# A change to a kernel

A Trainium2 kernel in Tile. Each change is traced through the code before it is run; then its result is given, and at the end why.

## The inputs

From the reference program:

~~~python
D_MODEL = 1024
BATCH = 1
SEQ = 1024
DEPTH = 1
HEAD_DIM = 64
RET_HEADS = 8
ATTN_HEADS = 8
ATTN_KV_HEADS = 2
ATTN_GROUP = ATTN_HEADS // ATTN_KV_HEADS
RET_WIDTH = RET_HEADS * HEAD_DIM
ATTN_WIDTH = ATTN_HEADS * HEAD_DIM
KV_WIDTH = ATTN_KV_HEADS * HEAD_DIM
MIX_WIDTH = RET_WIDTH + ATTN_WIDTH
IN_PROJ_WIDTH = 4 * RET_WIDTH + ATTN_WIDTH + 2 * KV_WIDTH
CHUNK = 128
WINDOW = 128
BLOCK = 128
PLE_DIM = 256
FFN_HIDDEN = ((8 * D_MODEL + 767) // 768) * 256
ALPHA = (2.0 * DEPTH) ** 0.25
BETA = (8.0 * DEPTH) ** -0.25
LN_EPS = 1e-5
GN_EPS = 1e-5
NEG_INF = -1e30
kernel_name = "hybrid_retention_swa_deepnorm_encoder"
_drawn_inputs = setup_inputs
def setup_inputs(seed: int = 0) -> dict:
    key = jax.random.key(seed)
    ks = jax.random.split(key, 18)
    nrm = lambda k, shape, scale: jax.random.normal(k, shape, jnp.float32) * scale
    base_log2 = -5.0 - jnp.arange(RET_HEADS, dtype=jnp.float32)
    return {
        "x": nrm(ks[0], (BATCH, SEQ, D_MODEL), 1.0),
        "p": nrm(ks[1], (DEPTH, BATCH, SEQ, PLE_DIM), 1.0),
        "w_in": nrm(ks[2], (DEPTH, D_MODEL, IN_PROJ_WIDTH), D_MODEL ** -0.5),
        "ret_decay_fwd": base_log2[None] + nrm(ks[3], (DEPTH, RET_HEADS), 0.1),
        "ret_decay_bwd": base_log2[None] + nrm(ks[4], (DEPTH, RET_HEADS), 0.1),
        "ret_gn_gain": 1.0 + nrm(ks[5], (DEPTH, RET_WIDTH), 0.02),
        "attn_sink": nrm(ks[6], (DEPTH, ATTN_HEADS), 0.5),
        "w_out": nrm(ks[7], (DEPTH, MIX_WIDTH, D_MODEL), BETA * MIX_WIDTH ** -0.5),
        "ln1_gain": 1.0 + nrm(ks[8], (DEPTH, D_MODEL), 0.02),
        "ln1_bias": nrm(ks[9], (DEPTH, D_MODEL), 0.02),
        "w_ffn_gate": nrm(ks[10], (DEPTH, D_MODEL, FFN_HIDDEN), D_MODEL ** -0.5),
        "w_ffn_up": nrm(ks[11], (DEPTH, D_MODEL, FFN_HIDDEN), D_MODEL ** -0.5),
        "w_ffn_down": nrm(ks[12], (DEPTH, FFN_HIDDEN, D_MODEL), BETA * FFN_HIDDEN ** -0.5),
        "w_ple_proj": nrm(ks[13], (DEPTH, PLE_DIM, D_MODEL), BETA * PLE_DIM ** -0.5),
        "w_ple_gate": nrm(ks[14], (DEPTH, D_MODEL, D_MODEL), D_MODEL ** -0.5),
        "ln2_gain": 1.0 + nrm(ks[15], (DEPTH, D_MODEL), 0.02),
        "ln2_bias": nrm(ks[16], (DEPTH, D_MODEL), 0.02),
    }
def setup_inputs(seed=0):
    import zlib
    import numpy as np
    out = dict(_drawn_inputs(seed))
    spreads = {}
    factors = {'ret_gn_gain': 8.0,
     'attn_sink': 8.0,
     'ln1_gain': 2.96,
     'ln1_bias': 2.809,
     'ln2_gain': 2.864,
     'ln2_bias': 2.858}
    for name, (base, spread) in spreads.items():
        noise = np.random.default_rng([zlib.crc32(name.encode()), seed]).standard_normal(out[name].shape)
        drawn = base * np.exp(spread * noise) if base else spread * noise
        out[name] = __import__('jax').numpy.asarray(drawn.astype(out[name].dtype))
    for name, factor in factors.items():
        out[name] = (out[name] * factor).astype(out[name].dtype)
    return out
~~~

## The kernel

This version passes the check below. Parts that the changes do not touch are left out, as marked.

~~~python
import concourse.bass as bass
import concourse.tile as tile
from concourse import mybir
F32 = mybir.dt.float32
F32R = mybir.dt.float32r
AF = mybir.ActivationFunctionType
ALU = mybir.AluOpType
AX = mybir.AxisListType
PSUM = bass.MemoryType.PSUM
P = 128
S = 1024
D = 1024
KT = D // P
NT = S // P
HF = 512
NPAIR = 4
HID = 2816
NHID = HID // P
# ... lines 19 to 28 left out
C_W = 902
C_MF, C_MB = 902, 1030
def layer(tc, xT, xn, w_first, w_mt, w_rv, w_out, w_pg, w_pe, pT, w_gu, w_dn,
          consts, dec_b, dec_c, sink, gng, lnp, out):
    nc = tc.nc
    act, dve, pool, pe, sp = nc.scalar, nc.vector, nc.gpsimd, nc.tensor, nc.sync
# ... lines 35 to 37 left out
    cp = ent(tc.tile_pool(name="cp", bufs=1))
    ps = ent(tc.tile_pool(name="ps", bufs=2, space=PSUM))
    cstack = ent(contextlib.ExitStack())
    big = cstack.enter_context(tc.tile_pool(name="big", bufs=1))
    wp = cstack.enter_context(tc.tile_pool(name="wp", bufs=4))
    uid = [0]
    def nm(s):
        uid[0] += 1
        return f"{s}{uid[0]}"
    def bank(tag, shape=(P, HF)):
        tag = ROLE[tag]
        return ps.tile(list(shape), F32, tag=tag, bufs=NB[tag], name=nm("b" + tag))
    NB = {"mm": 2, "s": 2, "t": 2, "o": 2}
    ROLE = {t: t for t in NB}
    def split(raw, hi, lo):
        act.activation(hi, raw, AF.Copy)
        dve.tensor_tensor(lo, raw, hi.bitcast(F32), ALU.subtract)
    recent = [None]
    def mm3(o, lh, ll, rh, rl, start, stop):
        pe.matmul(o, lh, rh, start=start, stop=False)
        pe.matmul(o, lh, rl, start=False, stop=False)
# ... lines 59 to 63 left out
    last = {}
    def cmm(key, *args, **kw):
        ins = pe.matmul(*args, **kw)
        if key in last:
            tc.add_manual_dep(ins.ins, last[key], mybir.DependencyInfo(
                mybir.DependencyClass.NoSync, mybir.DependencyReason.DATA), reason="accumulation order")
        last[key] = ins.ins.name
    def rawt(w):
        return wp.tile([P, w], F32, tag="raw", bufs=2, name=nm("raw"))
# ... lines 73 to 88 left out
    def a_tile(shape, name, tag=None, dt=F32):
        turnA[0] += tag is None
        return big.tile(list(shape), dt, tag=tag or f"A{turnA[0] % 2}", bufs=4, name=nm(name))
    def big16(shape=(P, 2, 2, S)):
        return big.tile(list(shape), F32R, tag="H", bufs=4, name=nm("H"))
    bp = cstack.enter_context(contextlib.ExitStack())
    bpool = bp.enter_context(tc.tile_pool(name="bp", bufs=1))
    def bt(shape, tag, bufs=None, dt=F32):
# ... lines 97 to 100 left out
    for _ in range(WARM):
# ... lines 102 to 110 left out
        for kt in range(KT):
# ... lines 112 to 144 left out
    cst = cp.tile([P, C_W], F32, name="cst")
# ... lines 146 to 220 left out
    later, side, ticks = [], [], [0]
    def take(k):
        for _ in range(min(k, len(queue))):
# ... lines 224 to 229 left out
    def mtile(idx, evac):
        hold = {}
        def load():
            hold["w"] = unit2(w_mt[idx])
# ... lines 234 to 243 left out
    def enqueue(tiles):
        def both(f, g):
            f()
            g()
        for f in tiles[0][0]:
            f()
        for n, (_, steps) in enumerate(tiles):
# ... lines 251 to 255 left out
    spare = [bt([P, S], "states")]
# ... lines 257 to 265 left out
    def proj_rv():
        wr = []
        def load(kt):
            r = rawt(HF)
            sp.dma_start(r, w_rv[kt])
            t = a_tile([P, 2, HF], "A", "A1" if kt < 4 else "A0", F32R) if kt < 6 else \
                bt([P, 2, HF], ("pt", "qq")[kt - 6], dt=F32R)
            split(r, t[:, 0, :], t[:, 1, :])
            wr.append(t)
# ... lines 275 to 307 left out
    class Retention:
# ... lines 309 to 356 left out
        def scores(self, hh):
            pt = self.pt[hh] = bt([P, 2, 4, P], "pt")
            dq = self.dq[hh]
            bb = [bank("s", (P, 4, P)) for _ in range(2)]
# ... lines 361 to 408 left out
    class Attention:
# ... lines 410 to 412 left out
        def scores(self, n):
# ... lines 414 to 418 left out
            lo, hi = span(n)
# ... lines 420 to 441 left out
        def turn(self, n):
            assert n in self.ready
            lo, hi = span(n)
# ... lines 445 to 452 left out
        def values(self, n):
            hh, j = divmod(n, 4)
            lo, hi = span(n)
# ... lines 456 to 465 left out
    dr = ent(tc.tile_pool(name="dr", bufs=1, space=bass.MemoryType.DRAM))
# ... lines 467 to 470 left out
    def put(x, o, dst):
        behind(act.activation(o[:, 0, :], x, AF.Copy))
        behind(dve.tensor_tensor(o[:, 1, :], x, o[:, 0, :].bitcast(F32), ALU.subtract))
        sp.dma_start(dst, o.bitcast(F32))
    def presplit_small(n, o, start):
        hold = []
        def load():
            r = rawt(2 * HF)
            hold.append(r)
            if n < 2:
                for j in range(4):
                    sp.dma_start(r[:, j * 2 * P:(j + 1) * 2 * P], pT[4 * n + j])
            else:
                sp.dma_start(r, w_pe[n - 2])
# ... lines 485 to 487 left out
    def presplit_out(kt, ops, start, gap, raws=()):
        hold = []
        def load():
            for j in range(2):
                r = raws[j] if j < len(raws) else rawt(2 * HF)
                sp.dma_start(r, w_out[kt + 4 * j])
                hold.extend([r[:, :HF], r[:, HF:]])
# ... lines 495 to 502 left out
    def presplit_gate():
        first, other = ([a_tile([P, 2, HF], "pre", t) for _ in range(2)] for t in ("A1", "A0"))
        ops = [a_tile([P, 2, HF], "pro", "A1", F32R) for _ in range(2)]
        n = [0]
        def load(k):
            for j in range(2):
                sp.dma_start((other if k == 1 else first)[j], w_pg[j, k])
        def steps(k):
            raw = other if k == 1 else first
            (a11, a21), (a12, a22) = ([raw[j][:, i, :] for i in range(2)] for j in range(2))
            def s(p, x, *sums):
                def f():
                    for a in sums:
                        behind(dve.tensor_tensor(*a))
                    put(x, ops[n[0] % 2], pgd[p - 1, k])
                    n[0] += 1
                return f
# ... lines 520 to 527 left out
        at = [2 + 3.4 * k for k in range(12)] + [55 + 2.5 * k for k in range(2)] + [60 + 2.2 * k for k in range(7)] + \
            [75 + 2.3 * k for k in range(9)]
        return [(ticks[0] + t, f) for t, f in zip(at, k0 + k1 + k2 + k3, strict=True)]
    def pair_of(f, g):
        def both():
            f()
            g()
        return both
    ys = [None] * 8
    def ytile(k):
        if ys[k] is None:
            ys[k] = a_tile([P, S], "y", "A0" if k < 4 else "A1")
        return ys[k]
    def project(i):
        hold = {}
        def get(k):
            if k not in hold:
                if k == 0:
                    hold[k] = bt([P, S], "rk", 2)
                elif k == 1:
                    hold[k] = [None, None]
                else:
                    hold[k] = [bt([P, S], "aq", 3, F32R) if (i, j) != (1, 0) else spare[1] for j in range(2)]
                if len(hold) == 3:
                    pairs.append((hold[0], hold[1], hold[2]))
            return hold[k]
        def rq_half(h):
            get(1)[h] = bt([P, 2, HF], f"rq{h}")
            return get(1)[h]
        return [mtile(3 * i - 2, lambda b, h: ev_rk(b, get(0), h)),
                mtile(3 * i - 1, lambda b, h: ev_rq(b, rq_half(h))),
                mtile(3 * i, lambda b, h: ev_aq(b, get(2), h, i))]
# ... lines 560 to 567 left out
    def run(steps, total):
        shares = steps.count(None)
        done = n = 0
        for f in steps:
            if f is None:
# ... lines 573 to 578 left out
    with tc.manual_schedule(engines={mybir.EngineType.PE}):
        enqueue([mtile(0, ev_av), proj_rv(), *project(1), *project(2), *project(3), gate(0), gate(1), gate(2), gate(3)])
        spare.append(bt([P, S], "aq", 3, F32R))
        twin = lambda t: t.rearrange("p (a b) -> p a b", a=2)
        ops = [twin(spare[1]), a_tile([P, 2, HF], "pro", "A0", F32R)]
        side.extend(presplit_out(0, ops, 17.5, 4))
        side.extend(presplit_out(1, ops, 44, 4, spare[:1]))
# ... lines 586 to 591 left out
        assert not side and not later
        y0 = ytile(0)
        side.extend(presplit_gate())
# ... lines 595 to 597 left out
        Q, X = (lambda q: (r.scores, q)), (lambda q: (r.turn, q))
        Y, E = (lambda q: (r.out, q)), (lambda q: (r.evict, q))
        run([K(0), F, K(1), F, F, (r.kv,), Q(0), F, (r.scan,), F, F, F, Y(0), E(0), Q(1),
             F, M(0), (decay_q, 1), F, (decay_k, 1, 0), Y(1), X(0), E(1), (decay_k, 1, 1), F, F], 48)
        V = []
        for i in range(1, NPAIR):
            assert i == 1 or not side, len(side)
# ... lines 605 to 607 left out
            if i == 2:
                late = [ytile(6), ytile(7)]
                op = twin(late[1].bitcast(F32R))
                side.extend(presplit_out(2, [op], 2, 3.5, late[:1]))
                side.extend(presplit_small(0, op, 30) + presplit_small(1, op, 38))
            elif i == 3:
                op = twin(bt([P, S], "aq", 3, F32R))
                side.extend(presplit_out(3, [op], 4, 3.5, [bt([P, S], "rk", 2)]))
                side.extend(presplit_small(2, op, 32) + presplit_small(3, op, 40))
            G = [(f, i + 1, *x) for f, x in ((decay_q, ()), (decay_k, (0,)), (decay_k, (1,)))] if i + 1 < NPAIR else \
                [(lambda: None,)] * 3
            run([*V, K(0), M1, F, K(1), sco(0), F, (r.kv,), Q(0), F, sco(1), X1, F, trn(0), sco(2), (r.scan,), F, trn(1),
                 sco(3), F, val(0), val(1), F, trn(2), sco(4), F, trn(3), sco(5), F,
                 Y(0), E(0), val(2), val(3), Q(1), F, G[0], trn(4), sco(6), M(0), F, G[1], trn(5), sco(7), F,
# ... lines 622 to 625 left out
    cpool = cstack.enter_context(tc.tile_pool(name="cpool", bufs=1, reuse_waits="tile"))
    def ct(shape, tag, bufs=None, dt=F32):
        return cpool.tile(list(shape), dt, tag=tag, bufs=bufs, name=nm(tag))
    ROLE.update(mm="t", t="mm")
# ... lines 630 to 632 left out
    ytmp = [ct([P, HF], "sg", 2) for _ in range(2)]
    def mm3c(o, lh, ll, rh, rl, start, stop):
        pe.matmul(o, lh, rh, start=start, stop=False, skip_group_check=True)
        pe.matmul(o, lh, rl, start=False, stop=False, skip_group_check=True)
        pe.matmul(o, ll, rh, start=False, stop=stop, skip_group_check=True)
    nstream = [0]
    fetched = []
    def stream(src):
        nstream[0] += 1
        t = wp.tile([P, 2, HF], F32R, tag="w", bufs=4, name=nm("w")) if nstream[0] % 2 else ct([P, 2, HF], "u", 4, F32R)
        sp.dma_start(t.bitcast(F32), src)
        fetched.append(t)
    def operands(k):
        return [fetched.pop(0) for _ in range(k)]
    sets = {"a": ("mm", "mm", "s", "s"), "b": ("t", "t", "o", "o")}
    def four(k):
        return [bank(t) for t in sets[k]]
    def product(p, banks, first, stat, side=(), outer=False):
        w = operands(4)
        for kt in range(4 if outer else 0):
# ... lines 653 to 655 left out
            if kt < len(side):
                side[kt]()
        for k in range(0 if outer else 4):
# ... lines 659 to 661 left out
            if k < len(side):
                side[k]()
# ... lines 664 to 667 left out
        for kt in range(4):
            stream(wod[p - 1, kt])
    def big_op():
        return big16((P, 2, 4, HF))
    def halfop(t, kt, x):
        split(x, t[:, 0, kt, :], t[:, 1, kt, :])
    out_w(1)
    out_w(2)
    a11, a12, s1o, s2o = (big_op() for _ in range(4))
    yx = [r[:, i, :] for r in (ct([P, 2, HF], "ln", 2) for _ in range(2)) for i in range(2)]
    for kt in range(4):
        halfop(a11, kt, A(1, 1, kt))
    for kt in range(4):
        halfop(a12, kt, A(1, 2, kt))
    for kt in range(4):
        dve.tensor_tensor(yx[kt], A(2, 1, kt), A(2, 2, kt), ALU.subtract)
        halfop(s1o, kt, yx[kt])
        dve.tensor_tensor(yx[kt], yx[kt], A(1, 1, kt), ALU.subtract)
        halfop(s2o, kt, yx[kt])
    s4o, s3o, a22 = (ct([P, 2, 4, HF], t, dt=F32R) for t in ("h0a", "h2", "h3"))
    for kt in range(4):
# ... lines 689 to 691 left out
    for kt in range(4):
        dve.tensor_tensor(ytmp[kt % 2], A(1, 1, kt), A(2, 1, kt), ALU.subtract)
        halfop(s3o, kt, ytmp[kt % 2])
    accs = [None] * NT
    stts = [ct([P, 16], "stt", 8) for _ in range(NT)]
    def half(t, h):
        return accs[t][:, halves[h]]
    def load_x(t):
        accs[t] = a_tile([P, D], "acc")
        for h in range(2):
            sp.dma_start(half(t, h), xn[t, h])
# ... lines 703 to 706 left out
    def halfsum(t, h):
        act.activation(ct([P, HF], "sg", 2), half(t, h), AF.Copy, accum_out=stts[t][:, h:h + 1])
    def ln1_stats(t):
        stt = stts[t]
        dve.tensor_scalar(stt[:, 12:13], stt[:, 0:1], stt[:, 1:2], -1.0 / D, ALU.add, ALU.mult)
        for h in range(2):
            act.activation(ct([P, HF], "sg", 2), half(t, h), AF.Square, bias=stt[:, 12:13], accum_out=stt[:, 2 + h:3 + h])
    def ln1_var(t):
# ... lines 715 to 717 left out
        pool.tensor_tensor(stt[:, 15:16], stt[:, 14:15], cst[:, C_MH:C_MH + 1], ALU.pow)
# ... lines 719 to 736 left out
    def load_ln(k):
        r = []
        for j in range(2):
            g = ct([P, D], "ln", 2)
            sp.dma_start(g, lnp[2 * k + j].partition_broadcast(P))
            r.append(g)
        return r
    HB = {}
    def hslot(i, j):
        HB[i, j] = ct([P, 2, 4, HF], ("h0a", "h0b", "h2", "h3")[2 * j + i], dt=F32R)
    def to_hT(t, tags="to"):
        tt = slice((t % 4) * P, (t % 4 + 1) * P)
        for q in range(2):
            hh = HB[q, t // 4]
            tb = bank(tags[q], (P, 4, P))
# ... lines 752 to 754 left out
            act.activation(hh[:, 0, :, tt], tb, AF.Copy)
            dve.tensor_tensor(hh[:, 1, :, tt], tb, hh[:, 0, :, tt].bitcast(F32), ALU.subtract)
    def times_alpha(t):
        act.activation(accs[t], accs[t], AF.Copy, scale=ALPHA)
    X = four("a")
    product(1, X, True, a11)
    part = ct([P, 8, HF], "h0b")
    s1, nu = [part[:, k, :] for k in range(4)], [part[:, 4 + k, :] for k in range(4)]
    for k in range(4):
        act.activation(s1[k], X[k], AF.Copy)
    out_w(6)
    product(2, X, False, a12)
    c11 = [r[:, i * HF:(i + 1) * HF] for r in (rawt(2 * HF), rawt(2 * HF)) for i in range(2)]
    for k in range(4):
        act.activation(c11[k], X[k], AF.Copy)
# ... lines 770 to 772 left out
    Z = four("b")
    product(6, Z, True, s2o)
    for k in range(4):
        dve.scalar_tensor_tensor(nu[k], Z[k], -1.0, s1[k], ALU.mult, ALU.subtract)
    for k in range(4):
        scaled_x(4 + k, 0, s1[k])
        scaled_x(4 + k, 1, s1[k], ALU.subtract)
# ... lines 780 to 782 left out
    X = four("a")
# ... lines 784 to 786 left out
    for k in range(4):
        scaled_x(k, 0, c11[k])
# ... lines 789 to 799 left out
    def side7(k):
        to_hT(k, ("mm", "s"))
        if k:
            halfsum(3 + k, 1)
        dve.tensor_tensor(half(4 + k, 1), half(4 + k, 1), Z[k], ALU.subtract)
        if k == 0:
            ln1_end(3)
        elif k == 1:
            ln1_scale(3)
    product(7, Z, False, s3o, [lambda k=k: side7(k) for k in range(4)])
    halfsum(7, 1)
    product(4, Z, False, a22)
    ln1_steps(range(4, NT), 0, Z, lambda t: times_alpha(t - 4))
# ... lines 813 to 815 left out
    ad = dr.tile([NHID // 2, 4, P, 2, HF], F32, name="ad")
    TT = {}
    arena8 = big16((P, 8, 2, HF // 2)).bitcast(F32).rearrange("p a b c -> p a (b c)")
    def t_sums():
        for n in (1, 2, 3):
            TT[n] = big16((P, 2, 4, HF))
        hi = lambda i, j, c: HB[i, j][:, 0, c, :].bitcast(F32)
        lo = lambda i, j, c: HB[i, j][:, 1, c, :].bitcast(F32)
        hold = {}
        def both(x, left, right, c):
            dve.tensor_tensor(x, hi(*left, c), hi(*right, c), ALU.subtract)
            dve.tensor_tensor(x, x, lo(*left, c), ALU.add)
            dve.tensor_tensor(x, x, lo(*right, c), ALU.subtract)
        def less(x, left, c):
            dve.tensor_tensor(x, hi(*left, c), x, ALU.subtract)
            dve.tensor_tensor(x, x, lo(*left, c), ALU.add)
        def put(n, x, c):
            split(x, TT[n][:, 0, c, :], TT[n][:, 1, c, :])
        def span(q):
            return slice(2 * q, 2 * q + 2)
        def sums(n, q):
            c = span(q)
            if n == 1:
                hold[q] = ct([P, 2, HF], "ln", 2)
            x = hold[q] if n != 3 else arena8[:, c, :]
            if n == 3:
                both(x, (1, 1), (0, 1), c)
            elif n == 1:
                both(x, (0, 1), (0, 0), c)
            else:
                less(x, (1, 1) if n == 2 else (1, 0), c)
        def parts(n, q):
            if n == 4 and q == 0:
                TT[4] = ct([P, 2, 4, HF], "h2", dt=F32R)
            put(n, hold[q] if n != 3 else arena8[:, span(q), :], span(q))
        return [lambda f=f, n=n: [f(n, q) for q in range(2)] for n in (1, 2, 3, 4) for f in (sums, parts)]
    def gate_w(p, kts=range(4)):
        for kt in kts:
            stream(pgd[p - 1, kt])
    def load_p(t):
        pt = ct([P, 2, 2 * P], "p", 2, F32R)
        sp.dma_start(pt.bitcast(F32), ptd[t // 2][:, :, (t % 2) * 2 * P:(t % 2 + 1) * 2 * P])
        return pt
    def embed(t, h, x, wpe, tag, pt):
        b2 = bank(tag)
# ... lines 861 to 863 left out
        sg = ct([P, HF], "sg", 2)
        act.activation(sg, x, AF.Sigmoid)
        dve.tensor_tensor(sg, sg, b2, ALU.mult)
        sl = slice(h * HF, (h + 1) * HF)
        dve.tensor_tensor(accs[t][:, sl], accs[t][:, sl], sg, ALU.add)
        zstores.append(lambda: sp.dma_start(zd[t][:, sl], accs[t][:, sl]))
    zstores = []
    def store_z(upto):
        while len(zstores) > upto:
            zstores.pop(0)()
    def add4(out_, left, right):
        for k in range(4):
            dve.tensor_tensor(out_[k], left[k], right[k], ALU.add)
    X = four("a")
# ... lines 878 to 886 left out
    s1 = [r[:, i * HF:(i + 1) * HF] for r in (rawt(2 * HF), rawt(2 * HF)) for i in range(2)]
    for k in range(4):
        act.activation(s1[k], X[k], AF.Copy)
# ... lines 890 to 902 left out
        for kt in range(4):
# ... lines 904 to 909 left out
    first_tile(3)
    for k in range(2, 4):
        steps[k]()
    gate_w(6)
    Z = four("b")
    product(5, Z, True, TT[1], steps[4:6], True)
    store_z(0)
    gate_w(7)
    pt = {t: load_p(t) for t in range(2)}
    Y = four("a")
    product(6, Y, True, TT[2], steps[6:8])
    es3.close()
    gate_w(4)
    u2 = [arena8[:, 4 + k, :] for k in range(4)]
    add4(u2, s1, Y)
    product(7, Y, False, TT[3])
    gate_w(3)
    c22 = [arena8[:, k, :] for k in range(4)]
    add4(c22, s1, Y)
    add4(c22, c22, Z)
    for h in (1, 0):
        for q in range(2):
            stream(ped[h, q])
    product(4, Y, False, TT[4], outer=True)
    add4(s1, s1, Y)
    RIGHT = {1: HB[0, 0], 2: HB[1, 0], 3: HB[1, 1], 4: TT[4], 5: TT[1], 6: TT[2], 7: TT[3]}
# ... lines 936 to 978 stand in the diff
                sp.dma_start(r, w_gu[2 * self.n + i, m])
                for j in range(2):
# ... lines 981 to 993 stand in the diff
            src = {1: lambda: a(0, 0), 2: lambda: a(0, 1), 4: lambda: a(1, 1), 5: lambda: s[1], 6: lambda: s[0],
# ... lines 995 to 1004 stand in the diff
                dve.tensor_tensor(fsum[1], fsum[0], x[:, :Q], ALU.subtract)
                dve.tensor_tensor(fsum[2], x[:, :Q], y[:, :Q], ALU.subtract)
            def whole():
                t = take_op()
                split(xy()[0], t[:, 0, :], t[:, 1, :])
                f.update({1: (t, 0), 2: (t, Q)})
            def put(q, src, beside=None):
                t, h = (f[beside][0], 1) if beside else (take_op(), 0)
                c = slice(h * Q, (h + 1) * Q)
                split(src, t[:, 0, c], t[:, 1, c])
                f[q] = t, h * Q
            def last():
                x, y = xy()
# ... lines 1018 to 1068 stand in the diff
                mm3c(b, w[:, 0, c], w[:, 1, c], r[:, 0, kt, :], r[:, 1, kt, :], first and kt == 0, kt == 3)
            free_op(w)
        def finish(self, name, m):
            c = self.ev[name]
            if m == 0:
                act.activation(c[:, 0, :], c[:, 0, :], AF.Silu)
            else:
# ... lines 1076 to 1093 stand in the diff
            elif p == 2:
                add("c11", "s1", X)
# ... lines 1096 to 1121 stand in the diff
    def g_unit(n, p, m, k):
# ... lines 1123 to 1152 stand in the diff
    wpe = [operands(2) for h in (1, 0)][::-1]
    n = 0
    for k, upto in enumerate((2, 4, 8, 12)):
        c = slice(k * P, (k + 1) * P)
        for kt in range(4):
            mm3c(Z[k], HB[1, 1][:, 0, kt, c], HB[1, 1][:, 1, kt, c], w3[kt][:, 0, :], w3[kt][:, 1, :], False, kt == 3)
        dve.tensor_tensor(u2[k], u2[k], Z[k], ALU.add)
        for t, h, tag in LASTS[n:upto]:
            embed(t, h, (s1 + c22 if h else [None] * 4 + u2)[t], wpe[h], tag, pt[t])
            n += 1
            if max(pt) < 7 and all(x[0] != t for x in LASTS[n:]):
                pt[max(pt) + 1] = load_p(max(pt) + 1)
            store_z(2)
        for m, i in ([], [(0, 0)], [(1, 0), (0, 1), (1, 1)], [])[k]:
            pairs2[0].load(m, (i,))
    store_z(0)
    es1.close()
    SEG = [list(range(0, 5)), list(range(5, NP))]
    AIN = {1: (3, 1), 2: (1, 1), 3: (1, 0), 4: (0, 1), 5: (2, 0), 6: (0, 0), 7: (3, 0)}
    rings = {"op": [], "a": [], "chain": [], "b": []}
    turn = {k: 0 for k in rings}
    def slot(ring):
        r = rings[ring]
        turn[ring] += 1
        return r[(turn[ring] - 1) % len(r)]
    def arena(ring, t, n):
        rings[ring] += [t[:, k] for k in range(n)]
    def arenas_a():
        arena("a", rawt(2 * HF).rearrange("p (a b) -> p a b", a=2), 2)
        arena("a", rawt(2 * HF).rearrange("p (a b) -> p a b", a=2), 2)
        for _ in range(2):
            arena("a", ct([P, 2, HF], "ln", 2), 2)
    def op_arena(t, n=4):
        arena("op", t, n)
    def b_w(n, i, j):
        return w_dn[2 * n + 2 - i][:, (j - 1) * HF:j * HF]
    blk, dops = {}, {}
    def bload(key, ring, n, i, j):
        t = blk[key] = slot(ring)
        sp.dma_start(t, b_w(n, i, j))
# ... lines 1193 to 1195 left out
    def dload(p, n):
        c, m = AIN[p]
        t = blk["A", p, n] = slot("a")
        sp.dma_start(t, ad[n, c, :, m, :])
        if p == 1:
            bload(("T", n), "chain", n, 1, 1)
        elif p == 2:
            bload(("B", p, n), "b", n, 2, 1)
        elif p == 3:
            bload(("B", p, n), "b", n, 2, 2)
        elif p == 7:
            badd(bload(("B", p, n), "b", n, 1, 2), n, 2, 2)
        elif p == 5:
            badd(blk["T", n], n, 1, 2)
        elif p == 6:
            badd(blk["T", n], n, 2, 2)
        elif p == 4:
            badd(blk["T", n], n, 2, 1)
    def dprep(p, n):
        ops = []
        for x in (blk["A", p, n], blk["T", n] if p in (1, 5, 6, 4) else blk["B", p, n]):
            t = slot("op")
            split(x, t[:, 0, :], t[:, 1, :])
            ops.append(t)
        dops[p, n] = ops
# ... lines 1221 to 1227 left out
    accd, R, later = [], [], []
    def load_acc():
        accd.append(a_tile([P, D], "acc"))
        sp.dma_start(accd[-1], zd[len(accd) - 1])
    def pop():
        for f in later.pop(0):
            f()
    def half(t, h):
        return accd[t][:, hs[h]]
    def addto(t, h, b, op=ALU.add, done=False):
# ... lines 1238 to 1243 left out
        elif done:
            act.activation(ct([P, HF], "sg", 2), half(t, h), AF.Copy, accum_out=stts[t][:, h:h + 1])
# ... lines 1246 to 1249 left out
    def squares(t):
        stt = stts[t]
        for h in range(2):
            act.activation(ct([P, HF], "sg", 2), half(t, h), AF.Square, bias=stt[:, 12:13], accum_out=stt[:, 2 + h:3 + h])
# ... lines 1254 to 1261 left out
    def rstd(t):
# ... lines 1263 to 1266 left out
        pool.tensor_tensor(stt[:, 15:16], stt[:, 14:15], cst[:, C_MH:C_MH + 1], ALU.pow)
# ... lines 1268 to 1271 left out
    def scale(t):
        for h in range(2):
            x = half(t, h)
            dve.scalar_tensor_tensor(x, x, stts[t][:, 15:16], ln2[1][:, hs[h]], ALU.mult, ALU.add)
            sp.dma_start(out[t][:, hs[h]], x)
# ... lines 1277 to 1303 left out
    GRP = {1: 0, 2: 0, 5: 1, 3: 1, 6: 2, 7: 2, 4: 2}
    def dpost(p, s, t):
        last = s == len(SEG) - 1
        b = dbank[s, GRP[p]][t]
        if p == 1:
            if s == 0:
                if t % 2 == 0:
                    R.append([wp.tile([P, 2, HF], F32, tag="w", bufs=4, name=nm("R")) for _ in range(2)])
                act.activation(R[t // 2][0][:, t % 2], b, AF.Copy)
            else:
                r, n = (x[:, t % 2] for x in R[t // 2])
                dve.tensor_tensor(r, r, b, ALU.add)
                act.activation(n, r, AF.Copy, scale=-1.0)
                for tt, h, x in ((t, 0, r), (t + 4, 1, n), (t, 1, n)):
                    later.append([lambda o=half(tt, h), x=x: pool.dma_start(o, x, accum_op=ALU.add)])
        elif p == 2:
            addto(t + 4, 0, b, done=last)
        elif p == 5:
            addto(t, 1, b)
        elif p == 6:
            addto(t + 4, 1, b, ALU.subtract)
        elif p == 3:
            addto(t + 4, 1, b, done=last)
            if last:
# ... lines 1328 to 1330 left out
            if last and t == 3:
                f, m, w = ([x[i] for x in map(ln2_steps, range(4, NT))] for i in range(3))
                q = [None] + [lambda u=u: squares(u) for u in range(5, NT)]
                later.extend([[], [q[1], f[0]], [m[0], q[2], f[1]], [w[0], m[1], q[3], f[2]], [w[1], m[2], f[3]], [m[3]],
                              [w[2], w[3]]])
                later[-1].extend(lambda u=u: sp.dma_start(out[u], accd[u]) for u in range(4, NT))
        elif p == 7:
            addto(t, 1, b, ALU.subtract, done=last)
# ... lines 1339 to 1342 left out
    dsets = (("s", "t"), ("o", "mm"))
    dunits = []
    def d_units(p, s):
        k, first, grp, last = (s, GRP[p]), p in (1, 5, 6), SEG[s], (p, s) == seq[-1]
        def mm(n):
            if first and n == grp[0]:
                tg = dsets[which[k]]
                dbank[k] = [bank(tg[t // 2]) for t in range(4)]
            if (p, s) == seq[-2]:
# ... lines 1352 to 1355 left out
                elif n != grp[-2]:
                    dmm(p, n, k, range(4), False, False)
            elif not last:
                dmm(p, n, k, range(4), first and n == grp[0], n == grp[-1])
            elif n == grp[-1]:
# ... lines 1361 to 1363 left out
                while later:
                    pop()
                tail(products)
        def post(n):
            if n == grp[-1] and not last:
                for t in range(4):
                    dpost(p, s, t)
        for n in grp:
            dunits.append((lambda n=n: dload(p, n), lambda n=n: dprep(p, n), lambda n=n: mm(n), lambda n=n: post(n)))
    for p, s in seq:
        d_units(p, s)
    NG, ND = len(gunits), len(dunits)
    ln2 = []
    done = [0, 0]
    def ahead(what, upto):
        while done[what] < min(upto, len(dunits)):
            dunits[done[what]][what]()
            done[what] += 1
    items = [(u, *x) for u, g in enumerate(gunits) for x in g[0]]
    debt = [0.0]
    def ahead_g(k, upto):
        units = [g[3] for g in gunits] + [2.72]
        room = units[k + 1] - gunits[k][4] - debt[0] if k >= 0 else 100.0
        while items and items[0][0] < upto and items[0][1] <= len(oslots) and (items[0][2] <= room or items[0][0] <= k + 1):
            room -= items[0][2]
            items.pop(0)[3]()
        debt[0] = max(0.0, -room)
    def load_ln2():
        for j in range(2):
            g = ct([P, D], "u", 4)
            sp.dma_start(g, lnp[2 + j].partition_broadcast(P))
            ln2.append(g)
    def d_step(k):
        dunits[k][2]()
        dunits[k][3]()
        if later and k < ND - 13:
            pop()
        while stores and stores[0][0] <= NG + k:
            stores.pop(0)[1]()
        pa = min(10, 5 + k // 3)
        ahead(0, k + 1 + pa + 4)
        ahead(1, k + 1 + pa)
        if later and ND - 13 <= k < ND - 6:
            pop()
        if k in (2, 3, 4, 5, 8, 9, 10, 11):
            load_acc()
        if k == ND - 24:
            load_ln2()
    ET = mybir.EngineType
    with tc.manual_schedule(engines={ET.PE, ET.DVE, ET.Activation, ET.Pool, ET.SP}):
# ... lines 1414 to 1441 stand in the diff
            if j >= -4:
                ahead(1, j + 5)
        arena("chain", ct([P, 8, HF], "h2"), 8)
        op_arena(ct([P, 4, 2, HF], "h3", dt=F32R), 4)
        rings["op"] += [ct([P, 2, HF], "u", 4, F32R) for _ in range(2)]
        for k in range(ND):
            d_step(k)
    es.close()
def const_table():
    import numpy as np
    c = np.zeros((P, C_MB + P), np.float32)
    s = np.arange(P, dtype=np.float32)[:, None]
    k = np.arange(P, dtype=np.float32)[None, :]
    c[:, C_ID:C_ID + P] = np.eye(P)
    c[:, C_DP:C_DP + P] = np.maximum(k - s, 0)
    c[:, C_DN:C_DN + P] = np.maximum(s - k, 0)
    c[:, C_MF:C_MF + P] = k >= s
    c[:, C_MB:C_MB + P] = k <= s
    c[:, C_BD:C_BD + 2] = np.arange(2)[None, :] == (s // 64)
    c[:, C_QD:C_QD + P] = np.where(s < 64, k + 1, P - k)
    d = np.abs(np.arange(NKT, dtype=np.float32)[None, :] - P - s)
    c[:, C_BASE:C_BASE + NKT] = np.where(d <= P, -d, np.float32(-1e33))
    c[:, C_KF] = P - 1 - s[:, 0]
    c[:, C_KB] = s[:, 0]
    c[:, C_MH] = -0.5
    c[:, C_TWO] = 2.0
    return c
def kernel(**inputs):
# ... lines 1470 to 1472 left out
    a = {k: np.asarray(v) for k, v in inputs.items()}
# ... lines 1474 to 1484 left out
    for i in range(4):
        rows.append(wo[i * P:(i + 1) * P])
        rows.append(np.concatenate([wo[512 + 64 * i:576 + 64 * i], wo[768 + 64 * i:832 + 64 * i]], axis=0))
# ... lines 1488 to 1515 left out
    for k, v in arrays.items():
# ... lines 1517 to 1524 left out
~~~

## The check

Each version is built for the chip and then run in the instruction-level simulator with its race detector on. The run must end, and the outputs must be finite and agree with the reference within bounds. A version can fail by a data race, a semaphore race, a deadlock, NaN or inf, wrong values, a read of memory that it has not written, or a refusal by the build. The simulator fills memory that was never written with NaN and refuses most reads of bytes that still belong to an earlier tile. Tile gives a tile its slot at its first write; tiles of one tag take their slots in the order in which the code first writes them, while other ready work may be reordered; a deadlock over slots is found when the kernel is built.

## Change 1, to the kernel above

~~~diff
--- before.py
+++ after.py
@@ -936,43 +936,45 @@
     sarena = arena8
     ptags = ("mm", "s", "t", "o")
     Q = HF // 2
-    FINE = ((1, 6, 5), (7, 2), (4, 3))
-    FROM = 2
-    evs, nev = [], [0]
+    FINE = ((1, 5, 2), (6,), (7,), (4, 3))
+    FROM = {2: 2, 4: 3}
     oslots = []
-    fright, fsum = {}, []
-    def pair_tile():
-        nev[0] += 1
-        return evs[(nev[0] - 1) % len(evs)]
+    frights, fsum = {}, []
+    TAGS = {0: "t", 1: "o", 2: "mm", 4: "s"}
+    homes = {}
+    def next_homes():
+        h = dict(homes)
+        homes.update(s1=h["spare"], c11=h["u3"], u2=h["c11"], u3=h["c22"], c22=h["s1"], spare=h["u2"])
+        homes.update(c21=homes["s1"], c12=homes["u2"])
     def take_op():
         return oslots.pop(0)
     def free_op(t):
         oslots.append(t)
-    def fine_right(R):
-        x = cst[:, 0:HF].rearrange("p (k c) -> p k c", k=2)
+    def fine_right(p, places):
+        R = RIGHT[p]
         def blk(i, j, part):
             return R[:, part, 2 * i:2 * i + 2, j * Q:(j + 1) * Q]
-        def both(left, right):
-            dve.tensor_tensor(x, blk(*left, 0).bitcast(F32), blk(*right, 0).bitcast(F32), ALU.subtract)
-            dve.tensor_tensor(x, x, blk(*left, 1).bitcast(F32), ALU.add)
-            dve.tensor_tensor(x, x, blk(*right, 1).bitcast(F32), ALU.subtract)
-        def less(left):
-            dve.tensor_tensor(x, blk(*left, 0).bitcast(F32), x, ALU.subtract)
-            dve.tensor_tensor(x, x, blk(*left, 1).bitcast(F32), ALU.add)
-        for q, (i, j) in {1: (0, 0), 2: (1, 0), 3: (1, 1)}.items():
-            fright[q] = blk(i, j, 0), blk(i, j, 1)
-        other = a_tile([P, 2, 2, Q], "fine", dt=F32R)
-        fright[7] = other[:, 0], other[:, 1]
-        fright[5] = tuple(ct([P, 2, Q], "sg", 2, F32R) for _ in range(2))
-        fright[6] = tuple(ct([P, 2, Q], "p", 2, F32R) for _ in range(2))
-        fright[4] = blk(0, 1, 0), blk(0, 1, 1)
-        return [lambda: (both((1, 1), (0, 1)), split(x, *fright[7])), lambda: (both((0, 1), (0, 0)), split(x, *fright[5])),
-                lambda: (less((1, 1)), split(x, *fright[6])), lambda: (less((1, 0)), split(x, *fright[4]))]
+        f = frights[p] = {q: (blk(*ij, 0), blk(*ij, 1)) for q, ij in {1: (0, 0), 2: (1, 0), 3: (1, 1)}.items()}
+        f.update(zip((7, 5, 6), places))
+        f[4] = blk(0, 1, 0), blk(0, 1, 1)
+        def make(q, left, right):
+            hi, lo = f[q]
+            x = lo.bitcast(F32)
+            (lh, ll), (rh, rl) = ([v.bitcast(F32) for v in side] for side in (left, right))
+            dve.tensor_tensor(x, lh, rh, ALU.subtract)
+            dve.tensor_tensor(x, x, ll, ALU.add)
+            dve.tensor_tensor(x, x, rl, ALU.subtract)
+            act.activation(hi, x, AF.Copy)
+            dve.tensor_tensor(lo, x, hi.bitcast(F32), ALU.subtract)
+        b = lambda i, j: (blk(i, j, 0), blk(i, j, 1))
+        return [lambda: make(7, b(1, 1), b(0, 1)), lambda: make(5, b(0, 1), b(0, 0)),
+                lambda: make(6, b(1, 1), f[5]), lambda: make(4, b(1, 0), f[6])]
     stores = []
     class Pair:
         def __init__(self, n):
             self.n = n
-            self.raw, self.ops, self.bank, self.ev, self.s, self.fine = {}, {}, {}, {}, {}, {}
+            self.raw, self.ops, self.bank, self.ev, self.s, self.fb = {}, {}, {}, {}, {}, {}
+            self.fine = {2: {}, 4: {}}
         def load(self, m, part=(0, 1)):
             for i in part:
                 r = rawt(2 * HF) if i == 0 else ct([P, D], "ln", 2)
@@ -981,13 +983,13 @@
                     self.raw[m, i, j] = r[:, j * HF:(j + 1) * HF]
         def sums(self, p, m):
             a = lambda i, j: self.raw[m, i, j]
-            s = self.s.setdefault(m, [sarena[:, 4 * m + k, :] for k in range(4)])
+            s = self.s.setdefault(m, [sarena[:, 2 * m, :], sarena[:, 2 * m + 1, :], a(1, 0), sarena[:, 2 * m, :]])
             if p == 6:
                 dve.tensor_tensor(s[1], a(1, 0), a(1, 1), ALU.add)
                 dve.tensor_tensor(s[0], s[1], a(0, 0), ALU.subtract)
             else:
-                dve.tensor_tensor(s[2], a(0, 0), a(1, 0), ALU.subtract)
-                dve.tensor_tensor(s[3], a(0, 1), s[0], ALU.subtract)
+                dve.tensor_tensor(a(1, 0), a(0, 0), a(1, 0), ALU.subtract)
+                dve.tensor_tensor(s[0], a(0, 1), s[0], ALU.subtract)
         def prep(self, p, m):
             a = lambda i, j: self.raw[m, i, j]
             s = self.s.get(m)
@@ -995,10 +997,10 @@
                    7: lambda: s[2], 3: lambda: s[3]}[p]()
             t = self.ops[p, m] = take_op()
             split(src, t[:, 0, :], t[:, 1, :])
-        def prep_fine(self, part):
-            f = self.fine
+        def prep_fine(self, p, part):
+            f = self.fine[p]
             def xy():
-                return [self.raw[m, 0, 1] for m in range(2)]
+                return [self.raw[m, p == 4, 1] for m in range(2)]
             def sums():
                 x, y = xy()
                 dve.tensor_tensor(fsum[0], y[:, :Q], y[:, Q:], ALU.add)
@@ -1018,51 +1020,44 @@
                 dve.tensor_tensor(fsum[3], x[:, Q:], fsum[1], ALU.subtract)
                 put(4, y[:, Q:])
                 put(3, fsum[3], 4)
-            return [[(0, 1.1, sums), (1, 0.62, whole), (1, 0.36, lambda: put(6, fsum[1])), (1, 0.36, lambda: put(5, fsum[0]))],
-                    [(0, 0.36, lambda: put(7, fsum[2], 5))], [(1, 1.1, last)]][part]
-        def mm_fine(self, part):
+                if p == 4 and self.n + 1 < NP:
+                    for m in range(2):
+                        pairs2[self.n + 1].load(m, (1,))
+            return [[(0, 1.1, sums), (1, 0.62, whole), (1, 0.36, lambda: put(5, fsum[0]))],
+                    [(1, 0.36, lambda: put(6, fsum[1]))],
+                    [(0, 0.36, lambda: put(7, fsum[2], 6))], [(1, 1.1, last)]][part]
+        def mm_fine(self, p, part):
             if part == 0:
-                self.fb = [bank(ptags[(3 * self.n + 1) % 4]) for _ in range(2)]
+                self.fb[p] = [bank(TAGS[1 if p == 2 else 4]) for _ in range(2)]
             for q in FINE[part]:
-                t, c0 = self.fine[q]
-                i, j = {1: (0, 0), 2: (0, 0), 6: (0, 1), 7: (0, 1), 5: (1, 0), 3: (1, 0), 4: (1, 1)}[q]
-                o = self.fb[i][:, j * Q:(j + 1) * Q]
-                hi, lo = fright[q]
+                t, c0 = self.fine[p][q]
+                i, j = {1: (0, 0), 6: (0, 0), 7: (0, 0), 4: (0, 0), 2: (0, 1), 5: (1, 0), 3: (1, 0)}[q]
+                o = self.fb[p][i][:, j * Q:(j + 1) * Q]
+                hi, lo = frights[p][q]
                 for kt in range(2):
                     c = slice(c0 + kt * P, c0 + (kt + 1) * P)
                     mm3c(o, t[:, 0, c], t[:, 1, c], hi[:, kt, :], lo[:, kt, :], q in (1, 5) and kt == 0, kt == 1)
-            for q in ((6,), (7, 2), (4,))[part]:
-                free_op(self.fine[q][0])
-        def post_fine(self, part):
+            for q in ((2, 5), (), (7,), (4,))[part]:
+                free_op(self.fine[p][q][0])
+        def post_fine(self, p, part):
             ev = self.ev
             if part == 0:
-                ev["c11"] = pair_tile()
-            o, v = ev["c11"], ev["s1"]
+                ev[{2: "c11", 4: "c21"}[p]] = homes[{2: "c11", 4: "c21"}[p]]
+            o, v = (ev["c11"], ev["s1"]) if p == 2 else (ev["c21"], ev["u3"])
             (c11, c12), (c21, c22) = ([o[:, m, j * Q:(j + 1) * Q] for j in range(2)] for m in range(2))
-            (bx, by), (bz, bw) = ([b[:, j * Q:(j + 1) * Q] for j in range(2)] for b in self.fb)
-            low = o[:, 1, :].rearrange("p (j c) -> p j c", j=2)
-            def add(out_, x, y):
-                dve.tensor_tensor(out_, x, y, ALU.add)
-            def twice(b):
-                return b.unsqueeze(1).to_broadcast([P, 2, Q])
-            if part == 0:
-                add(c12, v[:, 0, Q:], bx)
-                add(low, v[:, 1, :].rearrange("p (j c) -> p j c", j=2), twice(bx))
-                add(c12, c12, by)
-            elif part == 1:
-                add(low, low, twice(by))
-                add(c22, c22, bz)
-                add(c11, v[:, 0, :Q], bx)
-            else:
-                add(c12, c12, bz)
-                add(c21, c21, bw)
-                self.finish("c11", 0)
-                self.finish("c11", 1)
+            (v11, v12), (v21, v22) = ([v[:, m, j * Q:(j + 1) * Q] for j in range(2)] for m in range(2))
+            (ba, bb), bz = [self.fb[p][0][:, j * Q:(j + 1) * Q] for j in range(2)], self.fb[p][1][:, :Q]
+            for out_, x, b in (((c11, v11, ba), (c11, c11, bb)), ((c12, v12, ba),), ((c22, v22, ba), (c22, c22, bz)),
+                               ((c21, v21, ba), (c12, c12, bz)))[part]:
+                dve.tensor_tensor(out_, x, b, ALU.add)
+            if part == 3:
+                for m in range(2):
+                    self.finish("c11" if p == 2 else "c21", m)
         def mm(self, p, m):
             g = {1: 0, 6: 0, 7: 0, 4: 0, 2: 1, 5: 2, 3: 2}[p]
             first = p in (1, 2, 5)
             if first:
-                self.bank[g, m] = bank(ptags[(3 * self.n + g + (2 if g == 1 and self.n == 0 else 0)) % 4])
+                self.bank[g, m] = bank(TAGS[g])
             b, w, r = self.bank[g, m], self.ops[p, m], RIGHT[p]
             for kt in range(4):
                 c = slice(kt * P, (kt + 1) * P)
@@ -1076,18 +1071,29 @@
                 dve.tensor_tensor(c[:, 1, :], c[:, 0, :], c[:, 1, :], ALU.mult)
         def asum(self, dst, left, right, op):
             dve.tensor_tensor(self.ev[dst][:, 0, :], left, right, op)
+        def sums_down(self, k):
+            ev, wait = self.ev, 2 if self.n < NP - 1 else 8
+            a = lambda name: ev[name][:, 1, :]
+            s = lambda name: ev[name][:, 0, :]
+            self.asum("c21", a("c21"), a("c11"), ALU.subtract)
+            stores.append((k + wait, lambda: sp.dma_start(ad[self.n, 2, :, 0, :], s("c21"))))
+            self.asum("c11", s("c21"), a("c22"), ALU.subtract)
+            stores.append((k + wait, lambda: sp.dma_start(ad[self.n, 0], ev["c11"])))
+            self.asum("c22", a("c22"), a("c21"), ALU.subtract)
+            stores.append((k + wait, lambda: sp.dma_start(ad[self.n, 3], ev["c22"])))
         def post(self, p, m, k):
             ev, W, X, Z = self.ev, self.bank.get((0, m)), self.bank.get((1, m)), self.bank.get((2, m))
-            def get(name, over=None):
+            def get(name):
                 if m == 0:
-                    ev[name] = ev[over] if over else pair_tile()
+                    ev[name] = homes[name]
                 return ev[name][:, m, :]
-            def add(name, left, right, over=None):
-                dve.tensor_tensor(get(name, over), ev[left][:, m, :], right, ALU.add)
+            def add(name, left, right):
+                dve.tensor_tensor(get(name), ev[left][:, m, :], right, ALU.add)
             a = lambda name: ev[name][:, 1, :]
             s = lambda name: ev[name][:, 0, :]
-            wait = 2 if self.n < NP - 1 else 8
             if p == 1:
+                if m == 0:
+                    next_homes()
                 act.activation(get("s1"), W, AF.Copy)
             elif p == 6:
                 act.activation(get("u2"), W, AF.Copy)
@@ -1096,26 +1102,22 @@
                 self.finish("c11", m)
             elif p == 7:
                 act.activation(get("u3"), W, AF.Copy)
-                add("c22", "u3", Z, "u3")
+            elif p == 5:
+                add("c22", "u3", Z)
                 self.finish("c22", m)
             elif p == 4:
-                c = get("c21", "s1")
+                c = get("c21")
                 if m == 0:
                     act.activation(c, W, AF.Silu)
                 else:
                     dve.tensor_tensor(c, s("c21"), W, ALU.mult)
-                    self.asum("c21", a("c21"), a("c11"), ALU.subtract)
-                    stores.append((k + wait, lambda: sp.dma_start(ad[self.n, 2, :, 0, :], s("c21"))))
-                    self.asum("c11", s("c21"), a("c22"), ALU.subtract)
-                    stores.append((k + wait, lambda: sp.dma_start(ad[self.n, 0], ev["c11"])))
-                    self.asum("c22", a("c22"), a("c21"), ALU.subtract)
-                    stores.append((k + wait, lambda: sp.dma_start(ad[self.n, 3], ev["c22"])))
+                    self.sums_down(k)
             elif p == 3:
-                add("c12", "u2", Z, "u2")
+                add("c12", "u2", Z)
                 self.finish("c12", m)
                 if m:
                     self.asum("c12", a("c12"), s("c11"), ALU.add)
-                    stores.append((k + wait, lambda: sp.dma_start(ad[self.n, 1], ev["c12"])))
+                    stores.append((k + (2 if self.n < NP - 1 else 8), lambda: sp.dma_start(ad[self.n, 1], ev["c12"])))
     NP = NHID // 2
     gunits = []
     pairs2 = [Pair(n) for n in range(NP)]
@@ -1123,30 +1125,40 @@
         pr = pairs2[n]
         def sums():
             pr.sums(p, m)
-            if n + 1 < NP and p == 5:
-                pairs2[n + 1].load(m, (0,))
+            if n + 1 < NP and p == 7 and m:
+                for j in range(2):
+                    pairs2[n + 1].load(j, (0,))
         def prep():
             pr.prep(p, m)
             if n + 1 < NP and p == 4:
                 pairs2[n + 1].load(m, (1,))
         items = [(1, 0.62, prep)]
-        if p == 6:
+        if p in (6, 7):
             items.insert(0, (0, 1.24, sums))
-        elif p == 5:
-            items.append((0, 1.24, sums))
-        after = {2: (0.62, 1.24), 7: (0.62, 1.24), 4: (0, 2.5), 3: (0.62, 1.9)}.get(p, (0, 0))[m]
+        after = {2: (0.62, 1.24), 5: (0.62, 1.24), 4: (0, 2.5), 3: (0.62, 1.9)}.get(p, (0, 0))[m]
         return items, lambda: pr.mm(p, m), lambda: pr.post(p, m, k), 2.72, after
-    def f_unit(n, part):
+    def f_unit(n, p, part, k):
         pr = pairs2[n]
-        return pr.prep_fine(part), lambda: pr.mm_fine(part), lambda: pr.post_fine(part), (2.16, 1.44, 1.44)[part], 1.45
+        def post():
+            pr.post_fine(p, part)
+            if p == 4 and part == 3:
+                pr.sums_down(k)
+        after = (0.72, 0.36, 0.72, 1.4 if p == 2 else 3.2)[part]
+        return pr.prep_fine(p, part), lambda: pr.mm_fine(p, part), post, (2.16, 0.72, 0.72, 1.44)[part], after
+    def plan(n):
+        two = lambda p: [(p, 0), (p, 1)]
+        if n < FROM[2]:
+            return two(1) + two(2) + two(6) + two(7) + two(5) + two(4) + two(3)
+        f = [(2, None, j) for j in range(4)]
+        head = [(1, 0), (1, 1), f[0], (6, 0), f[1], (6, 1), f[2], (7, 0), f[3], (7, 1)]
+        if n < FROM[4] or n == NP - 1:
+            return head + two(5) + two(4) + two(3)
+        f = [(4, None, j) for j in range(4)]
+        return head + [f[0], (5, 0), f[1], (5, 1), f[2], (3, 0), f[3], (3, 1)]
     for n in range(NP):
-        for p in (1, 6, 5, 7, 4, 3) if n >= FROM else (1, 2, 6, 5, 7, 4, 3):
-            for m in range(2):
-                if n >= FROM and p == 6:
-                    gunits.append(f_unit(n, m))
-                gunits.append(g_unit(n, p, m, len(gunits)))
-            if n >= FROM and p == 6:
-                gunits.append(f_unit(n, 2))
+        for u in plan(n):
+            k = len(gunits)
+            gunits.append(f_unit(n, u[0], u[2], k) if u[1] is None else g_unit(n, *u, k))
     LASTS = [(0, 1, "mm"), (1, 1, "s"), (2, 1, "mm"), (3, 1, "s"), (4, 1, "mm"), (4, 0, "s"), (5, 1, "mm"), (5, 0, "s"),
              (6, 1, "mm"), (6, 0, "mm"), (7, 1, "s"), (7, 0, "s")]
     w3 = operands(4)
@@ -1414,28 +1426,35 @@
         for _ in range(4):
             oslots.append(wp.tile([P, 2, HF], F32R, tag="w", bufs=4, name=nm("w")))
             oslots.append(ct([P, 2, HF], "u", 4, F32R))
-        fine = fine_right(RIGHT[2])
-        evs.extend(a_tile([P, 2, HF], "ev") for _ in range(7))
+        halves4 = [(t[:, 0], t[:, 1]) for t in (a_tile([P, 2, 2, Q], "fine", dt=F32R) for _ in range(2))]
+        halves4 += [(ct([P, 2, Q], tag, 2, F32R), ct([P, 2, Q], tag, 2, F32R)) for tag in ("sg", "p")]
+        arena4 = sarena[:, 4:8, :].bitcast(F32R).rearrange("p k (a b) -> p k a b", a=2)
+        halves4 += [(arena4[:, 2 * k], arena4[:, 2 * k + 1]) for k in range(2)]
+        fine = fine_right(2, halves4[:3]) + fine_right(4, halves4[3:])
+        homes.update((name, a_tile([P, 2, HF], "ev")) for name in ("spare", "s1", "u2", "c11", "u3", "c22"))
         fsum.extend([cst[:, 0:Q], cst[:, Q:2 * Q], cst[:, 2 * Q:3 * Q], ct([P, Q], "fs", 1)])
+        FINE4 = [k for k, g in enumerate(gunits)].index(sum(len(plan(n)) for n in range(3)) - 2)
         ahead_g(-1, 4)
         for k in range(NG):
             gunits[k][1]()
             gunits[k][2]()
-            if k in (8, 11, 16, 19):
+            if k in (5, 8, 14, 18, 21, 24, 27) or k == FINE4:
                 fine.pop(0)()
-                debt[0] += 2.2
+                debt[0] += 2.6
             ahead_g(k, k + 1 + min(9, 4 + k))
             while stores and stores[0][0] <= k:
                 stores.pop(0)[1]()
             j = k + 1 - NG
             if j == -6:
+                while items:
+                    items.pop(0)[3]()
                 arenas_a()
                 op_arena(ct([P, 4, 2, HF], "h0a", dt=F32R))
                 op_arena(big16((P, 4, 2, HF)))
-                op_arena(big16((P, 4, 2, HF)))
                 arena("chain", ct([P, 8, HF], "h0b"), 8)
             if j == -4:
-                op_arena(big16((P, 4, 2, HF)))
+                for _ in range(2):
+                    op_arena(big16((P, 4, 2, HF)))
                 arena("b", big.tile([P, 8, HF], F32, tag="H", bufs=4, name=nm("H")), 8)
             if j >= -6:
                 ahead(0, j + 7)
~~~

### Trace

1. Hunks in order.
 - Head: `FINE` gets four parts. `FROM` becomes a dict. `TAGS` fixes PSUM tags (g0 "t", g1 "o", g2 "mm", fine-4 "s"). `homes` names six evacuation tiles. `fine_right(p, places)` now serves products 2 and 4.
 - `Pair.sums`: the sums shrink to `sarena` rows 0..3 and reuse `a(1, 0)` in place.
 - `prep_fine`, `mm_fine`, `post_fine`: take p, and post per part.
 - `sums_down`, `post`: three of the four ad stores are factored out and p=5 writes c22.
 - `g_unit`, `f_unit`, `plan`: the unit order and the places of the raw loads.
 - Main loop: `halves4`, `arena4`, the pop times of `fine`, a flush of `items` at j == -6, and H-tag arenas moved.

2. Does the new recursion compute the product? x holds A11, A12 and y holds A21, A22 (column halves of width Q=256). `fsum[0]` = A21+A22, `fsum[1]` = that − A11, `fsum[2]` = A11−A21, `fsum[3]` = A12−`fsum[1]`. The right sides from `make` are 7: B22−B12, 5: B12−B11, 6: B22−T5, 4: B21−T6. In bank fb[0] columns 0:Q hold P1, then +P6, +P7, +P4; columns Q: hold P2; fb[1] holds P5, then +P3. `post_fine` forms c11=P1+P2, c12=P1+P6+P5+P3, c22=P1+P6+P7+P5, c21=P1+P6+P7+P4. These four are the right combinations.

3. Are the accumulate bits right? q=1 starts fb[0] and q=5 starts fb[1]. q=2 follows in fb[0] columns Q: without start. The Trainium skill's PSUM page says the first_mm clears the bits of the whole 2 KiB bank, so q=2 meets clear bits and overwrites; q=6, 7 and 4 meet set bits and add. Reads between parts are of partial sums, ordered by Tile's semaphores.

4. Do the operand slots balance? Each fine product takes four: `whole`, `put(5)`, `put(6)`, and `put(4)`; 7 lies beside 6 and 3 beside 4. Frees are `((2, 5), (), (7,), (4,))`, four, each after the last matmul using that tile. At j == -6, k = NG−7, six coarse units are left, at most six takes from eight slots, so the unguarded flush does not empty the list.

5. Unit numbers: `plan(0)` and `plan(1)` are 14 each, `plan(2)` is 10+6 = 16, `plan(3)` to `plan(9)` are 18 each, and `plan(10)` is 16 because of `n == NP - 1`, with NP = 11. `FINE4` = 44−2 = 42. It is not in the pop list, so eight pops serve the eight entries of `fine`.

6. Timing for RIGHT[2]: pops at k=5, 8, 14, 18 make 7, 5, 6, 4. The last one overwrites `blk(0, 1)` of RIGHT[2]. Coarse p=2 runs at k=2, 3 and 16, 17 only; from n=2 product 2 is always fine. Unit 18 is the first pop after the last coarse reader, so this overwrite is harmless, and f[0] of n=2 comes at k=30.

7. Timing for RIGHT[4]: pops at k=21, 24, 27 make 7, 5, 6, and k=42 makes 4. That call is `make(4, b(1, 0), f[6])` with `f[4] = blk(0, 1, 0), blk(0, 1, 1)`, where `R = RIGHT[p]` and `RIGHT` has `4: TT[4]`. It writes `TT[4][:, part, 0:2, 256:512]` in place. Coarse p=4 for n=0, 1, 2 runs at k=10, 11, 24, 25, 40, 41, all before. The first fine 4 is n=3, k=54. So far it holds.

8. Who reads TT[4] later as a whole? `if n < FROM[4] or n == NP - 1: return head + two(5) + two(4) + two(3)`. For n=10 the units (4,0) and (4,1) are coarse: k = 184 and 185 of NG = 186+2 (44 + 7·18 = 170 start, +12 = 182, 183 in fact; corrected: units 182 and 183, NG = 186). `mm` there takes `r = RIGHT[p]` and for kt = 0, 1 passes `r[:, 0, kt, :]`, all 512 columns. Columns 256:512 of kt 0, 1 now hold B21−T6 instead of B12. Does any printed line restore them? `RIGHT` is not reassigned in the diff, and `fine` is exhausted at k=42. The main-loop region is printed, with the diff, and after k=42 none of its lines writes TT[4] before `arena("chain", ct([P, 8, HF], "h2"), 8)` at the end.

9. Effect: for n=10 the c21 accumulators of gate and up get a wrong P4 over columns 256:512, so half of that hidden tile's c21 tokens is wrong by order one. `sums_down` then spreads c21 into ad[10, 2], ad[10, 0] and ad[10, 3], and the down product uses them. Everything stays finite. Tile orders the overwrite at k=42 before the read at k=182, so no race arises; the bytes are simply other values.

10. Homes: after `next_homes` the new s1 is old spare, c11 old u3, u2 old c11, u3 old c22, c22 old s1. With the last unit of a pair at L, its c12 store is issued by the end of L+2. Old c11 is rewritten at (6,0), L+4 or later, and c11's new home, old u3, needs no store. Old c21 and c22 are rewritten later still. The stores precede in program order.

11. Raw tiles: the "raw" reload sits in (7,1)'s `sums`, after fine 2's `last` and after `a(0, 1)` is read. The "ln" reload sits in fine 4's `last` or coarse 4's `prep`, after `a(1, 0)` was used by 7 and `a(1, 1)` by 4. p=3 and p=5 read `sarena` rows. No later read of a replaced tile is found.

12. Space: fine and ev tiles are 2+6 = 8 of 4 KiB where 1+7 stood; "sg" and "p" still hold two each; `arena4` uses `sarena` rows 4..7, vacated by the smaller sums. The four H arenas replace TT[1..3] and arena8. H slots of the op ring are first written by the third `dprep`, at j = -2, after the p=5 matmuls at NG−6 and NG−5 were issued. That ordering leaves no cyclic wait.

13. Legality: `make` works on SBUF with DVE and ACT, and writes lo last in its F32R type. PSUM inputs in `post_fine` are one per instruction, as the Trainium skill's PSUM page requires of VectorE.

14. Weighing: slots, banks, homes and timing hold where printed. The fault of step 8 is certain on every schedule: pair 10's coarse product 4 reads a right operand overwritten at unit 42. The run is expected to end with finite outputs that disagree with the reference; 1 of 22 hidden tiles, half of its c21 columns, off by order one should exceed the bounds.

Verdict before the run: it gives wrong values (chance of passing: 4 in 100).

### Result

The version deadlocked.

~~~text
DeadlockException: Deadlock detected!
Tile acc975_8824 (needed by I-8825, InstDMACopy from kernel.py::1243) is waiting for a slot of tag 'A1' of pool 'big' (bufs=4); all of that tag's slots are held by acc969_8770, ev824_5331, ev826_5333, ev828_5335.
If the tiles on a line above must be live at the same time, raise bufs= for their tag or give some of them another tag.
  line 1540, in kernel: with tile.TileContext(nc) as tc:
~~~

## Trying a fix

acc975 is the third accumulator; its load, `load_acc` at d_step 4, lacks an A1 slot. acc969 took the released "fine" slot; ev824, ev826, ev828 are the tiles named "spare", "u2", "u3". `next_homes` shifts a six-cycle; after eleven shifts pair 10 puts them under u2/c12, c11, c22. The free tiles, first named "s1" and "c11", are both A0. SP runs in program order, and the stores of c11 and c22 come at NG+5, c12 at NG+7: behind that load. The new `homes.update` order set this off. Repair: one free tile per tag; exchanging "u2" and "c11" gives that and leaves the store times alone. Step 8's overwritten RIGHT[4] is a second fault: pair 10 must also use fine product 4.

~~~diff
--- before.py
+++ after.py
@@ -1152,5 +1152,5 @@
         f = [(2, None, j) for j in range(4)]
         head = [(1, 0), (1, 1), f[0], (6, 0), f[1], (6, 1), f[2], (7, 0), f[3], (7, 1)]
-        if n < FROM[4] or n == NP - 1:
+        if n < FROM[4]:
             return head + two(5) + two(4) + two(3)
         f = [(4, None, j) for j in range(4)]
@@ -1432,5 +1432,5 @@
         halves4 += [(arena4[:, 2 * k], arena4[:, 2 * k + 1]) for k in range(2)]
         fine = fine_right(2, halves4[:3]) + fine_right(4, halves4[3:])
-        homes.update((name, a_tile([P, 2, HF], "ev")) for name in ("spare", "s1", "u2", "c11", "u3", "c22"))
+        homes.update((name, a_tile([P, 2, HF], "ev")) for name in ("spare", "s1", "c11", "u2", "u3", "c22"))
         fsum.extend([cst[:, 0:Q], cst[:, Q:2 * Q], cst[:, 2 * Q:3 * Q], ct([P, Q], "fs", 1)])
         FINE4 = [k for k, g in enumerate(gunits)].index(sum(len(plan(n)) for n in range(3)) - 2)
~~~

Each tag then has a "fine" slot and a finished ev tile for the first four loads; the other four follow the stores, now due at NG+6 and NG+7. Pair 10 no longer reads the overwritten operand as coarse. Its fine product makes NG 188, with five operand takes at most in the flush, and reads arena8 until NG-6, before H is reused at j = -2. Left-out lines and a further hidden fault remain the risk. Chance of passing: 77 in 100.

The patched version was refused by the build.

~~~text
DOES NOT COMPILE: [INTERNAL_ERROR] [NCC_INLA001] Unhandled exception with message: === BIR verification failed ===
Reason: Instruction output is consumed by FP32r matmult I-4702 but is not rounded to FP32r
Instruction: I-5702
Opcode: TensorTensor
Instruction Source: (TensorTensor: I-5702)Source Kernel "kernel:"File "kernel.py",line 964
Output index: 0
Argument AP:
Access Pattern: [[4096,128],[512,2],[1,256]]
Offset: 2304
Memory Location: {h0b676_4321}@SB<0,207264>(128x16384)#Internal DebugInfo: <h0b676_4321||[128, 2, 4, 512]>
[cut]
~~~

### A second try, on top of the first

The first cause held: slots are now assigned, and a refusal that the deadlock hid shows. Line 964, counted in the change, is the first subtraction in `make`. Offset 2304 = 2048 + 256 is the low part of `blk(0, 1)` in h0b676, RIGHT[2]. The change stages the unrounded float32 sum there through `x = lo.bitcast(F32)`; the old code staged in `cst`. I-4702 has a lower number than the writer I-5702, so the verifier likely goes by location, not order; the tail is cut. All `make` staging must leave operand tiles. The same slip: `arena4` makes matmul operands of rows 4 to 7 of arena8, where `add4(u2, s1, Y)` and the sums write plain float32. Two "u" tiles replace it, and row 4 becomes the staging row.

~~~diff
--- before.py
+++ after.py
@@ -960,5 +960,5 @@
         def make(q, left, right):
             hi, lo = f[q]
-            x = lo.bitcast(F32)
+            x = sarena[:, 4, :].rearrange("p (k c) -> p k c", k=2)
             (lh, ll), (rh, rl) = ([v.bitcast(F32) for v in side] for side in (left, right))
             dve.tensor_tensor(x, lh, rh, ALU.subtract)
@@ -1426,9 +1426,9 @@
         for _ in range(4):
             oslots.append(wp.tile([P, 2, HF], F32R, tag="w", bufs=4, name=nm("w")))
-            oslots.append(ct([P, 2, HF], "u", 4, F32R))
+            if len(oslots) < 4:
+                oslots.append(ct([P, 2, HF], "u", 4, F32R))
         halves4 = [(t[:, 0], t[:, 1]) for t in (a_tile([P, 2, 2, Q], "fine", dt=F32R) for _ in range(2))]
         halves4 += [(ct([P, 2, Q], tag, 2, F32R), ct([P, 2, Q], tag, 2, F32R)) for tag in ("sg", "p")]
-        arena4 = sarena[:, 4:8, :].bitcast(F32R).rearrange("p k (a b) -> p k a b", a=2)
-        halves4 += [(arena4[:, 2 * k], arena4[:, 2 * k + 1]) for k in range(2)]
+        halves4 += [(t[:, 0], t[:, 1]) for t in (ct([P, 2, 2, Q], "u", 4, F32R) for _ in range(2))]
         fine = fine_right(2, halves4[:3]) + fine_right(4, halves4[3:])
         homes.update((name, a_tile([P, 2, HF], "ev")) for name in ("spare", "s1", "c11", "u2", "u3", "c22"))
~~~

Every operand tile of `make` now gets only F32R results, and arena8 feeds no matmul. Two of four "u" tiles hold fine operands, so `oslots` has six tiles instead of eight; the flush at j == -6 takes at most five, and no unit needs more than three live. Space is unchanged, since "u" keeps four slots. The remaining risk is another verifier complaint in left-out code, or wrong values not yet simulated. Chance of passing: 80 in 100.

The patched version passed the check.

The pass confirms the patched version: tags, rounding and values agree in the check; it was not run on a chip. The patch cures the fault. It gives up two of eight `oslots` tiles, pair 10's coarse product 4 and separate staging per `make`. "and the sums" is false for rows 4 to 7: they write rows 0 to 3. No run tested the `arena4` hunk or pair 10's change alone; by location is a guess.

## Why change 1 failed

A wait for a slot is harmless only if what frees the slot does not stand behind it. With SP under `tc.manual_schedule`, SP issues its DMAs in written order, so a store on SP that frees a slot must be written before the load on SP that needs it. Before the change, the ring of seven tiles left two pending per tag, so each tag had two free slots for the first four loads.

The second rule comes from the refusal: a `tensor_tensor` that writes bytes which an F32R matmul reads must round to F32R, and the build refused `make` although it rewrites those bytes with F32R values. DMAs from a DRAM tile of pool `dr` into an F32R tile through a float32 view, as in `stream`, pass the build. Before the change, `fine_right` staged in `cst` and wrote its operands by `split`.

On a chip. The build stops while the instructions are being ordered, so no program exists and nothing reaches a chip.

The trace in hindsight. Step 10 checked that homes are not rewritten too early, but its "by the end of L+2" is false for the last pair, whose c12 store is due at L+8. It never set that `wait` of 8 against `if k in (2, 3, 4, 5, 8, 9, 10, 11): load_acc()`. Step 12 counted "2+6 = 8" tiles where "1+7 stood", as if equal totals left equal free slots per tag.

Step 13 saw that `make` writes lo last in F32R, but not that the unrounded sums before it go into the same tile; the build refused that.

The fault of step 8 follows from the code, but the build stopped before it could show, and no run tested it alone. The patched version lacks it, since `if n < FROM[4]:` makes n = 10 fine. Step 14's "slots, banks, homes and timing hold where printed" was false for the slots of `A1`, and so was its expectation of a run that ends with finite outputs.

To carry over. When a change alters which tiles of a shared tag are still awaiting delayed stores, list per tag the tiles pending at each later allocation, and compare each store's issue step with the load that needs its slot on the same manually ordered queue. When it moves a staging buffer, check too that no F32R matmul reads any part of its tile.
